# Placement of the mirror-preparation units in the TensorEngine's issue order during prompt attention

A Trainium2 kernel in raw Bass, reviewed for correctness before it was run.

## The reference

~~~python
import functools
import jax, jax.numpy as jnp
from jax import lax
import numpy as np
D_MODEL = 1024
BATCH = 1
SEQ = 1024
DEPTH = 1
DEC_BATCH = 8
DEC_SEQ = 1
PAST_LEN = 8192
PAGE_SIZE = 128
POOL_WIDTH = D_MODEL // 2
POOL_WINDOWS = (2, 4, 8, 16)
N_POOL_GROUPS = len(POOL_WINDOWS)
POOL_GROUP_DIM = POOL_WIDTH // N_POOL_GROUPS
POOL_STATE_LEN = max(POOL_WINDOWS) - 1
N_HEADS = 8
QK_NOPE_DIM = 64
QK_ROPE_DIM = 32
QK_HEAD_DIM = QK_NOPE_DIM + QK_ROPE_DIM
V_HEAD_DIM = 64
MLA_WIDTH = N_HEADS * V_HEAD_DIM
Q_LORA_RANK = 384
KV_LORA_RANK = 256
MIX_WIDTH = POOL_WIDTH + MLA_WIDTH
IN_WIDTH = POOL_WIDTH + Q_LORA_RANK + KV_LORA_RANK + QK_ROPE_DIM
D_FF = 2816
CONV_WIDTH = 3
CONV_STATE_LEN = CONV_WIDTH - 1
ROPE_BASE = 10000.0
RMS_EPS = 1e-6
Q_BLOCK = 128
kernel_name = "hymba_pool_mla_convffn_step"
def rms_norm(x, g):
    xf = x.astype(jnp.float32)
    y = xf * lax.rsqrt(jnp.mean(xf * xf, axis=-1, keepdims=True) + RMS_EPS)
    return (y * g.astype(jnp.float32)).astype(x.dtype)
def rope_angles(pos):
    inv = ROPE_BASE ** (-jnp.arange(0, QK_ROPE_DIM, 2, dtype=jnp.float32) / QK_ROPE_DIM)
    ang = pos.astype(jnp.float32)[:, None] * inv[None, :]
    return jnp.cos(ang), jnp.sin(ang)
def apply_rope(x, cos, sin):
    x1, x2 = jnp.split(x.astype(jnp.float32), 2, axis=-1)
    return jnp.concatenate([x1 * cos - x2 * sin, x2 * cos + x1 * sin], axis=-1).astype(x.dtype)
def qk_gain(g):
    g_pe = g[QK_NOPE_DIM:]
    return jnp.concatenate([g[:QK_NOPE_DIM], g_pe, g_pe])
def mla_queries(c_q, pos, g_q_a, w_uq, g_qn):
    c_q = rms_norm(c_q, g_q_a)
    q = (c_q @ w_uq).reshape(c_q.shape[:2] + (N_HEADS, QK_HEAD_DIM))
    cos, sin = rope_angles(pos)
    q_pe = apply_rope(q[..., QK_NOPE_DIM:], cos[:, None, :], sin[:, None, :])
    q = jnp.concatenate([q[..., :QK_NOPE_DIM], q_pe], axis=-1)
    return rms_norm(q, qk_gain(g_qn))
def mla_latents(c_kv_raw, k_pe_raw, pos, g_kv_a):
    ckv = rms_norm(c_kv_raw, g_kv_a)
    cos, sin = rope_angles(pos)
    return ckv, apply_rope(k_pe_raw, cos, sin)
def mla_keys(ckv, kpe, w_uk, g_kn):
    k_nope = jnp.einsum('btc,chd->bthd', ckv, w_uk)
    k_pe = jnp.broadcast_to(kpe[:, :, None, :], k_nope.shape[:3] + (QK_ROPE_DIM,)).astype(k_nope.dtype)
    return rms_norm(jnp.concatenate([k_nope, k_pe], axis=-1), qk_gain(g_kn))
def mla_attend_prompt(q, ckv, kpe, w_uk, w_uv, g_kn):
    B, S = q.shape[:2]
    k = mla_keys(ckv, kpe, w_uk, g_kn).astype(jnp.float32)
    ckv_f = ckv.astype(jnp.float32)
    w_uv_f = w_uv.astype(jnp.float32)
    n_blocks = S // Q_BLOCK
    q_blocks = q.astype(jnp.float32).reshape(B, n_blocks, Q_BLOCK, N_HEADS, QK_HEAD_DIM).transpose(1, 0, 2, 3, 4)
    starts = jnp.arange(n_blocks, dtype=jnp.int32) * Q_BLOCK
    key_pos = jnp.arange(S, dtype=jnp.int32)
    scale = QK_HEAD_DIM ** -0.5
    def block(args):
        qb, start = args
        s = jnp.einsum('bqhd,bkhd->bhqk', qb, k) * scale
        q_pos = start + jnp.arange(Q_BLOCK, dtype=jnp.int32)
        s = jnp.where(key_pos[None, :] <= q_pos[:, None], s, -jnp.inf)
        p = jax.nn.softmax(s, axis=-1)
        ctx = jnp.einsum('bhqk,bkc->bqhc', p, ckv_f)
        return jnp.einsum('bqhc,chv->bqhv', ctx, w_uv_f)
    out = lax.map(block, (q_blocks, starts))
    return out.transpose(1, 0, 2, 3, 4).reshape(B, S, MLA_WIDTH).astype(q.dtype)
def mla_attend_sample(q, ckv_new, kpe_new, cache_ckv, cache_kpe, page_table, w_uk, w_uv, g_kn):
    B, Sq = q.shape[:2]
    qf = q.astype(jnp.float32)
    scale = QK_HEAD_DIM ** -0.5
    def update(carry, ckv_blk, kpe_blk, mask):
        m, l, acc = carry
        k = mla_keys(ckv_blk, kpe_blk, w_uk, g_kn).astype(jnp.float32)
        s = jnp.einsum('bqhd,bkhd->bhqk', qf, k) * scale
        if mask is not None:
            s = jnp.where(mask, s, -jnp.inf)
        m_new = jnp.maximum(m, jnp.max(s, axis=-1))
        alpha = jnp.exp(m - m_new)
        p = jnp.exp(s - m_new[..., None])
        l = l * alpha + jnp.sum(p, axis=-1)
        acc = acc * alpha[..., None] + jnp.einsum('bhqk,bkc->bhqc', p, ckv_blk.astype(jnp.float32))
        return (m_new, l, acc)
    init = (jnp.full((B, N_HEADS, Sq), -jnp.inf, jnp.float32),
            jnp.zeros((B, N_HEADS, Sq), jnp.float32),
            jnp.zeros((B, N_HEADS, Sq, KV_LORA_RANK), jnp.float32))
    def page_step(carry, phys):
        return update(carry, cache_ckv[phys], cache_kpe[phys], None), None
    carry, _ = lax.scan(page_step, init, page_table.T)
    causal = jnp.arange(Sq)[None, :] <= jnp.arange(Sq)[:, None]
    m, l, acc = update(carry, ckv_new, kpe_new, causal[None, None])
    ctx = acc / l[..., None]
    out = jnp.einsum('bhqc,chv->bqhv', ctx, w_uv.astype(jnp.float32))
    return out.reshape(B, Sq, MLA_WIDTH).astype(q.dtype)
def pool_mix(u, prefix, pos, w_pool, s_pool):
    B, S = u.shape[:2]
    P = POOL_STATE_LEN
    buf = jnp.concatenate([prefix.astype(u.dtype), u], axis=1)
    bf = buf.astype(jnp.float32)
    cs = jnp.concatenate([jnp.zeros((B, 1, POOL_WIDTH), jnp.float32), jnp.cumsum(bf, axis=1)], axis=1)
    end = cs[:, P + 1:P + 1 + S]
    diffs = []
    for g, w in enumerate(POOL_WINDOWS):
        ch = slice(g * POOL_GROUP_DIM, (g + 1) * POOL_GROUP_DIM)
        win = end[..., ch] - cs[:, P + 1 - w:P + 1 - w + S, ch]
        cnt = jnp.minimum(w, pos + 1).astype(jnp.float32)[None, :, None]
        diffs.append(win / cnt - bf[:, P:, ch])
    d = jnp.stack(diffs, axis=2)
    y = jnp.einsum('bsgc,gcd->bsgd', d, w_pool.astype(jnp.float32)).reshape(B, S, POOL_WIDTH)
    return (y * s_pool.astype(jnp.float32)).astype(u.dtype), buf[:, -P:]
def causal_dwconv(u, prefix, w, b):
    S = u.shape[1]
    buf = jnp.concatenate([prefix.astype(u.dtype), u], axis=1)
    y = b
    for k in range(CONV_WIDTH):
        y = y + buf[:, k:k + S] * w[k]
    return y, buf[:, -CONV_STATE_LEN:]
def trunk_layer(x, pos, pool_prefix, conv_prefix, attend, lp):
    h = rms_norm(x, lp['g_mix'])
    proj = h @ lp['w_in']
    u_pool, c_q, c_kv, k_pe = jnp.split(
        proj, [POOL_WIDTH, POOL_WIDTH + Q_LORA_RANK, POOL_WIDTH + Q_LORA_RANK + KV_LORA_RANK], axis=-1)
    pool_out, pool_state = pool_mix(u_pool, pool_prefix, pos, lp['w_pool'], lp['s_pool'])
    q = mla_queries(c_q, pos, lp['g_q_a'], lp['w_uq'], lp['g_qn'])
    ckv, kpe = mla_latents(c_kv, k_pe, pos, lp['g_kv_a'])
    attn_out = attend(q, ckv, kpe)
    g_out = lp['g_out']
    mixed = jnp.concatenate([rms_norm(pool_out, g_out[:POOL_WIDTH]),
                             rms_norm(attn_out, g_out[POOL_WIDTH:])], axis=-1)
    x = x + mixed @ lp['w_o']
    h2 = rms_norm(x, lp['g_ffn'])
    gate, conv_state = causal_dwconv(h2 @ lp['w_gate'], conv_prefix, lp['conv_w'], lp['conv_b'])
    x = x + (jax.nn.silu(gate) * (h2 @ lp['w_up'])) @ lp['w_down']
    return x, ckv, kpe, pool_state, conv_state
def setup_inputs(seed: int = 0) -> dict:
    key = jax.random.key(seed)
    ks = jax.random.split(key, 32)
    n_pages = PAST_LEN // PAGE_SIZE
    n_phys = (DEC_BATCH * n_pages * 5) // 4
    f32 = jnp.float32
    def nrm(k, shape, scale):
        return jax.random.normal(k, shape, f32) * scale
    def gain(k, shape):
        return 1.0 + 0.05 * jax.random.normal(k, shape, f32)
    perm = jax.random.permutation(ks[0], n_phys)[:DEC_BATCH * n_pages]
    return {
        "x_prompt": nrm(ks[1], (BATCH, SEQ, D_MODEL), 1.0),
        "x_sample": nrm(ks[2], (DEC_BATCH, DEC_SEQ, D_MODEL), 1.0),
        "cache_ckv": nrm(ks[3], (DEPTH, n_phys, PAGE_SIZE, KV_LORA_RANK), 1.0),
        "cache_kpe": nrm(ks[4], (DEPTH, n_phys, PAGE_SIZE, QK_ROPE_DIM), 1.0),
        "state_pool": nrm(ks[5], (DEPTH, DEC_BATCH, POOL_STATE_LEN, POOL_WIDTH), 1.0),
        "state_conv": nrm(ks[6], (DEPTH, DEC_BATCH, CONV_STATE_LEN, D_FF), 1.0),
        "page_table": perm.reshape(DEC_BATCH, n_pages).astype(jnp.int32),
        "g_mix": gain(ks[7], (DEPTH, D_MODEL)),
        "w_in": nrm(ks[8], (DEPTH, D_MODEL, IN_WIDTH), D_MODEL ** -0.5),
        "g_q_a": gain(ks[9], (DEPTH, Q_LORA_RANK)),
        "w_uq": nrm(ks[10], (DEPTH, Q_LORA_RANK, N_HEADS * QK_HEAD_DIM), Q_LORA_RANK ** -0.5),
        "g_qn": gain(ks[11], (DEPTH, QK_NOPE_DIM + QK_ROPE_DIM // 2)),
        "g_kv_a": gain(ks[12], (DEPTH, KV_LORA_RANK)),
        "w_uk": nrm(ks[13], (DEPTH, KV_LORA_RANK, N_HEADS, QK_NOPE_DIM), KV_LORA_RANK ** -0.5),
        "g_kn": gain(ks[14], (DEPTH, QK_NOPE_DIM + QK_ROPE_DIM // 2)),
        "w_uv": nrm(ks[15], (DEPTH, KV_LORA_RANK, N_HEADS, V_HEAD_DIM), KV_LORA_RANK ** -0.5),
        "w_pool": nrm(ks[16], (DEPTH, N_POOL_GROUPS, POOL_GROUP_DIM, POOL_GROUP_DIM), POOL_GROUP_DIM ** -0.5),
        "s_pool": gain(ks[17], (DEPTH, POOL_WIDTH)),
        "g_out": gain(ks[18], (DEPTH, MIX_WIDTH)),
        "w_o": nrm(ks[19], (DEPTH, MIX_WIDTH, D_MODEL), MIX_WIDTH ** -0.5),
        "g_ffn": gain(ks[20], (DEPTH, D_MODEL)),
        "w_gate": nrm(ks[21], (DEPTH, D_MODEL, D_FF), D_MODEL ** -0.5),
        "w_up": nrm(ks[22], (DEPTH, D_MODEL, D_FF), D_MODEL ** -0.5),
        "conv_w": nrm(ks[23], (DEPTH, CONV_WIDTH, D_FF), CONV_WIDTH ** -0.5),
        "conv_b": nrm(ks[24], (DEPTH, D_FF), 0.02),
        "w_down": nrm(ks[25], (DEPTH, D_FF, D_MODEL), D_FF ** -0.5),
    }
def reference(x_prompt, x_sample, cache_ckv, cache_kpe, state_pool, state_conv, page_table,
              g_mix, w_in, g_q_a, w_uq, g_qn, g_kv_a, w_uk, g_kn, w_uv, w_pool, s_pool,
              g_out, w_o, g_ffn, w_gate, w_up, conv_w, conv_b, w_down):
    B, S = x_prompt.shape[:2]
    past_len = page_table.shape[1] * PAGE_SIZE
    pos_prompt = jnp.arange(S, dtype=jnp.int32)
    pos_sample = past_len + jnp.arange(x_sample.shape[1], dtype=jnp.int32)
    yp, ys = x_prompt, x_sample
    ckv_p_l, kpe_p_l, pool_p_l, conv_p_l = [], [], [], []
    ckv_s_l, kpe_s_l, pool_s_l, conv_s_l = [], [], [], []
    for l in range(DEPTH):
        lp = {
            'g_mix': g_mix[l], 'w_in': w_in[l], 'g_q_a': g_q_a[l], 'w_uq': w_uq[l], 'g_qn': g_qn[l],
            'g_kv_a': g_kv_a[l], 'w_pool': w_pool[l], 's_pool': s_pool[l], 'g_out': g_out[l],
            'w_o': w_o[l], 'g_ffn': g_ffn[l], 'w_gate': w_gate[l], 'w_up': w_up[l],
            'conv_w': conv_w[l], 'conv_b': conv_b[l], 'w_down': w_down[l],
        }
        attend_p = functools.partial(mla_attend_prompt, w_uk=w_uk[l], w_uv=w_uv[l], g_kn=g_kn[l])
        pool0 = jnp.zeros((B, POOL_STATE_LEN, POOL_WIDTH), x_prompt.dtype)
        conv0 = jnp.zeros((B, CONV_STATE_LEN, D_FF), x_prompt.dtype)
        yp, ckv_p, kpe_p, pool_p, conv_p = trunk_layer(yp, pos_prompt, pool0, conv0, attend_p, lp)
        attend_s = functools.partial(mla_attend_sample, cache_ckv=cache_ckv[l], cache_kpe=cache_kpe[l],
                                     page_table=page_table, w_uk=w_uk[l], w_uv=w_uv[l], g_kn=g_kn[l])
        ys, ckv_s, kpe_s, pool_s, conv_s = trunk_layer(ys, pos_sample, state_pool[l], state_conv[l], attend_s, lp)
        ckv_p_l.append(ckv_p); kpe_p_l.append(kpe_p); pool_p_l.append(pool_p); conv_p_l.append(conv_p)
        ckv_s_l.append(ckv_s); kpe_s_l.append(kpe_s); pool_s_l.append(pool_s); conv_s_l.append(conv_s)
    new_ckv_prompt = jnp.stack(ckv_p_l)
    new_kpe_prompt = jnp.stack(kpe_p_l)
    new_pool_prompt = jnp.stack(pool_p_l)
    new_conv_prompt = jnp.stack(conv_p_l)
    new_ckv_sample = jnp.stack(ckv_s_l)
    new_kpe_sample = jnp.stack(kpe_s_l)
    new_pool_sample = jnp.stack(pool_s_l)
    new_conv_sample = jnp.stack(conv_s_l)
    return (yp, ys, new_ckv_prompt, new_kpe_prompt, new_pool_prompt, new_conv_prompt,
            new_ckv_sample, new_kpe_sample, new_pool_sample, new_conv_sample)
_drawn_inputs = setup_inputs
def setup_inputs(seed=0):
    import zlib
    import numpy as np
    out = dict(_drawn_inputs(seed))
    spreads = {}
    factors = {'conv_b': 7.269}
    for name, (base, spread) in spreads.items():
        noise = np.random.default_rng([zlib.crc32(name.encode()), seed]).standard_normal(out[name].shape)
        drawn = base * np.exp(spread * noise) if base else spread * noise
        out[name] = __import__('jax').numpy.asarray(drawn.astype(out[name].dtype))
    for name, factor in factors.items():
        out[name] = (out[name] * factor).astype(out[name].dtype)
    return out
~~~

## The kernel before

This version passed the check below.

Parts that the change does not touch are left out, as marked.

~~~python
from contextlib import ExitStack
import math
import numpy as np
import concourse.bass as bass
from concourse import mybir
F32 = mybir.dt.float32
F32R = mybir.dt.float32r
I32 = mybir.dt.int32
ALU = mybir.AluOpType
ACT = mybir.ActivationFunctionType
AX = mybir.AxisListType
P = 128
D = 1024
DC = D // P
SEQ = 1024
NB = 8
PAST = 8192
PAGE = 128
TOK = SEQ + NB
NT = SEQ // P + 1
PT = NT - 1
PW = D // 2
WINDOWS = (2, 4, 8, 16)
HIST = max(WINDOWS) - 1
NH, DN, DR, DV = 8, 64, 32, 64
DH = DN + DR
HR = DR // 2
RQ = 384
RK = 256
INW = PW + RQ + RK + DR
MIX = PW + NH * DV
FF = 2816
FC = FF // P
EPS = 1e-6
SCALE = DH ** -0.5
ROPE_BASE = 10000.0
MASKED = -3.0e38
PAGES = PAST // PAGE
# ... lines 39 to 41 left out
class Semaphores:
    def __init__(self):
        self.taken = []
    def alloc(self, nc, name):
        self.taken.append(nc.alloc_semaphore(name))
# ... lines 47 to 51 left out
SEMAPHORES = Semaphores()
class Ctx:
    def __init__(self, nc, stack, tag):
        self.nc, self.stack, self.tag = nc, stack, tag
    def sb(self, name, shape, dt=F32, side="left"):
        return self.stack.enter_context(self.nc.sbuf_tensor(f"{self.tag}_{name}", shape, dt, side=side))
    def at(self, name, shape, dt, offset):
        return self.nc.alloc_sbuf_tensor_at(f"{self.tag}_{name}", shape, dt, offset=offset)
    def ps(self, name, shape, dt=F32):
        return self.stack.enter_context(self.nc.psum_tensor(f"{self.tag}_{name}", shape, dt))
    def sem(self, name):
        return SEMAPHORES.alloc(self.nc, f"{self.tag}_{name}")
POST = [(0, 1, 0) for _ in range(NT)]
# ... lines 65 to 82 left out
def inputs_and_heads(nc, io, keep):
    WB = 4
    ORDER = [PT] + list(range(PT))
    LAG = 3
    STATE_AT = 4
# ... lines 88 to 525 left out
class Heads:
    HALF = 512
# ... lines 528 to 820 left out
    def queries_lo(self, dve):
        nc = self.nc
        G = 4 * DH
# ... lines 824 to 834 left out
    def vector(self, dve):
# ... lines 836 to 861 left out
        def scale_heads(i):
# ... lines 863 to 873 left out
            Q, K = self.Q(i), self.K(i)
# ... lines 875 to 917 left out
                                     ALU.mult))
        step(nc.vector.tensor_tensor(prod, keep.q_s[:], k_nat[0:NB, b], ALU.mult))
        step(nc.vector.tensor_reduce(keep.s_own[:], prod, AX.X, ALU.add))
    def gpsimd(self, pool):
        nc, keep, q_nat, rot = self.nc, self.keep, self.q_nat, self.rot
        step = Steps(pool, self.pool_step)
        def rotate(i):
            pool.wait_ge(self.q_scaled, i + 1)
            a, b_ = q_nat[:, i % 2, :, DN:DN + HR], q_nat[:, i % 2, :, DN + HR:DH]
            cos = keep.cos[:, i:i + 1, :].to_broadcast([P, NH, HR])
            sin = keep.sin[:, i:i + 1, :].to_broadcast([P, NH, HR])
            nc.gpsimd.tensor_tensor(rot[:, 0], a, cos, ALU.mult)
            nc.gpsimd.tensor_tensor(rot[:, 1], b_, sin, ALU.mult)
            nc.gpsimd.tensor_tensor(rot[:, 2], b_, cos, ALU.mult)
            step(nc.gpsimd.tensor_tensor(rot[:, 3], a, sin, ALU.mult))
            nc.gpsimd.tensor_tensor(a, rot[:, 0], rot[:, 1], ALU.subtract)
            nc.gpsimd.tensor_tensor(b_, rot[:, 2], rot[:, 3], ALU.add).then_inc(self.rotated, 1)
            pool.wait_ge(self.rotated, i + 1)
        for i in range(NT):
            rotate(i)
BIG, NONE, SIGN, SQUARE, LOG, GUESS, NORM, ARM, STEP, BETA, COEF = range(11)
def attend_prompt(nc, io, keep):
    with ExitStack() as stack:
        c = Ctx(nc, stack, "at")
        causal = keep.causal
        probs = c.sb("probs", [P, 4 * 512])
        pT = c.sb("pT", [P, 2, 2, SEQ])
        nmax = c.sb("nmax", [P, 4])
        total = c.sb("total", [P, 4])
        inv = c.sb("inv", [P, 4])
        S = c.ps("S", [P, 4 * 512])
        T = c.ps("T", [P, 2, 512])
        O = c.ps("O", [P, 2, 512])
        scored, masked, maxed, exped, normed = (c.sem(n) for n in ("scored", "masked", "maxed", "exped", "normed"))
        inverted = c.sem("inverted")
        turned, kept = c.sem("turned"), c.sem("kept")
        mixed, out_kept = c.sem("mixed"), c.sem("out_kept")
        mirror_step, norm_guessed, arm_made, arm_guessed, mirror_made = (
            c.sem("mirror_step"), c.sem("norm_guessed"), c.sem("arm_made"), c.sem("arm_guessed"), c.sem("mirror_made"))
        reflect_step, reflected = c.sem("reflect_step"), c.sem("reflected")
        row_stored, mirror_logged = c.sem("row_stored"), c.sem("mirror_logged")
        stat = [keep.mirror[:, n, :] for n in range(COEF + 1)]
        row_in, made_step, w_made, w_hi_set, q_stored, ckv_zeroed, ckv_in = (
            c.sem(n) for n in ("row_in", "made_step", "w_made", "w_hi_set", "q_stored", "ckv_zeroed", "ckv_in"))
        w_ukT = [c.at(f"w_ukT{n}", [DN, NH, P], F32, keep.dead + 4 * D + 8 * D * n) for n in range(2)]
        mirrorT = c.at("mirrorT", [DN, NH, NB], F32, keep.dead + 40 * D)
        mine, off = (keep.scratch[:, n * NB * NH:(n + 1) * NB * NH].rearrange("p (b h) -> p b h", h=NH) for n in range(2))
        items = [(hp, PT - 1 - i if hp % 2 else i, e) for hp in range(NH // 2) for i in range(PT)
                 for e in range(2)]
        start, before, holder, at = [], [], [-1] * 4, 0
        for n, (hp, i, e) in enumerate(items):
            banks = 1 + i // 4
            at += at % banks
            used = [(at + k) % 4 for k in range(banks)]
            start.append(used[0] * 512)
            before.append(max(holder[k] for k in used))
            for k in used:
                holder[k] = n
            at += banks
        follows = [next((m for m in range(len(items)) if before[m] > n), len(items)) for n in range(len(items))]
        span = lambda n, a, z: slice(start[n] + a, start[n] + z)
        REFLECT_AT = (8, 10, 12, 14)
        AFTER = {20: ("w", 0), 22: ("w", 1), 24: ("w", 2), 26: ("w", 3), 38: ("q", 0),
                 42: ("a", 0), 43: ("a", 1), 44: ("a", 2), 45: ("a", 3)}
        units, first_unit, end_unit, normed_at, number = [], [], [], [], {}
        for n, (hp, i, e) in enumerate(items):
            first_unit.append(len(units))
            units += [(n, a, min(4, i + 1 - a)) for a in range(0, i + 1, 4)]
            end_unit.append(len(units))
            if n in AFTER:
                number[AFTER[n]] = len(units)
                units.append(AFTER[n])
        for u in units:
            normed_at.append((normed_at[-1] if normed_at else 0) + (len(u) == 3))
        MIXED = 4
        block = stack.enter_context(nc.Block(no_gpsimd_drain=True))
        @block.sync
        def _(sp):
            sp.dma_start(keep.mixed_dram[:, 0:4, :], keep.mixT[:, 0:4, :]).then_inc(keep.mixed_stored, 16)
            for hp in range(NH // 2):
                sp.wait_ge(out_kept, PT * (hp + 1))
                sp.dma_start(keep.mixed_dram[:, 4 + hp, 0:SEQ], keep.mixT[:, 4 + hp, 0:SEQ]).then_inc(keep.mixed_stored, 16)
        @block.gpsimd
        def _(pool):
            step = Steps(pool, mirror_step)
            first = keep.v_row[:, :, 0]
            gather(nc, io, keep, 0, (0,))
            nc.gpsimd.memset(keep.ckv_s[:], 0.0).then_inc(ckv_zeroed, 1)
            pool.wait_ge(ckv_zeroed, 1)
            pool.dma_start(keep.ckv_s[0:NB, :], io["new_ckv_sample"][0, :, 0, :]).then_inc(ckv_in, 16)
            pool.dma_start(keep.q_dram.rearrange("b (h d) -> b h d", h=NH), keep.q_s[:, :, DN:DH]).then_inc(q_stored, 16)
            step(nc.gpsimd.memset(keep.s_new[:], MASKED))
            step(nc.gpsimd.tensor_scalar(off, keep.own[:], 1.0, -MASKED, ALU.subtract, ALU.mult))
            step(nc.gpsimd.tensor_tensor(mine, keep.own[:], keep.s_own[:].unsqueeze(1).to_broadcast([NB, NB, NH]),
                                         ALU.mult))
            nc.gpsimd.tensor_tensor(keep.s_new[0:NB], mine, off, ALU.add)
            pool.wait_ge(norm_guessed, 1)
            step(newton_rsqrt(nc.gpsimd, step, stat[STEP], stat[SQUARE], stat[GUESS], stat[LOG]))
            step(nc.gpsimd.tensor_tensor(stat[NORM], stat[SQUARE], stat[STEP], ALU.mult))
            step(nc.gpsimd.tensor_scalar(stat[SIGN], stat[SIGN], 2.0, -1.0, ALU.mult, ALU.add))
            step(nc.gpsimd.tensor_tensor(stat[ARM], stat[SIGN], first, ALU.mult))
            step(nc.gpsimd.tensor_tensor(stat[ARM], stat[ARM], stat[NORM], ALU.add))
            step(nc.gpsimd.tensor_tensor(stat[STEP], stat[SIGN], stat[NORM], ALU.mult))
            step(nc.gpsimd.tensor_tensor(first, first, stat[STEP], ALU.add))
            step(nc.gpsimd.tensor_tensor(stat[COEF], stat[STEP], stat[BIG], ALU.mult))
            step(nc.gpsimd.tensor_scalar(stat[COEF], stat[COEF], -1.0, None, ALU.mult))
            nc.gpsimd.tensor_tensor(stat[ARM], stat[ARM], stat[NORM], ALU.mult).then_inc(arm_made, 1)
            pool.wait_ge(arm_guessed, 1)
            step(nc.gpsimd.tensor_tensor(stat[STEP], stat[ARM], stat[GUESS], ALU.mult))
            step(nc.gpsimd.tensor_scalar(stat[STEP], stat[STEP], 1.0, -2.0, ALU.mult, ALU.add))
            step(nc.gpsimd.tensor_tensor(stat[BETA], stat[STEP], stat[GUESS], ALU.mult))
            nc.gpsimd.tensor_tensor(keep.w_row, keep.v_row, stat[BETA].unsqueeze(2).to_broadcast([NB, NH, DN]), ALU.mult)\
              .then_inc(mirror_made, 1)
            pool.wait_ge(mirror_made, 1)
            pool.dma_start(keep.w_dram.rearrange("b (h d) -> b h d", h=NH), keep.w_row).then_inc(row_stored, 16)
            pool.dma_start(keep.coef_dram, stat[COEF]).then_inc(row_stored, 16)
            pool.wait_ge(row_stored, 32)
            pool.dma_start(keep.w_mirror, row_broadcast(keep.w_dram[0:1, :], NH * DN)).then_inc(row_in, 16)
            pool.dma_start(keep.coef[:].rearrange("p b h -> p (b h)"), row_broadcast(keep.coef_dram, NB * NH))\
              .then_inc(row_in, 16)
            pool.wait_ge(row_in, 32)
            pool.wait_ge(kept, number["a", 3] + 1)
            for ck in range(2):
                nc.gpsimd.tensor_tensor(keep.fresh[:, 0, ck, :].rearrange("p (h d) -> p h d", h=NH),
                                        keep.w_mirror.rearrange("p (h d) -> p h d", h=NH),
                                        keep.u[:, ck, 0, :].unsqueeze(2).to_broadcast([P, NH, DN]), ALU.mult)\
                  .then_inc(made_step, 1)
                pool.wait_ge(made_step, ck + 1)
                nc.gpsimd.tensor_tensor(keep.fresh[:, 0, ck, :], keep.fresh[:, 0, ck, :], keep.w_uk[:, ck, :], ALU.add)\
                  .then_inc(w_made, 1)
            for ck in range(2):
                pool.wait_ge(w_hi_set, ck + 1)
                nc.gpsimd.tensor_tensor(keep.w_lo[:, 0, ck, :], keep.fresh[:, 0, ck, :],
                                        keep.w_hi[:, 0, ck, :].bitcast(F32), ALU.subtract)
            pool.wait_ge(ckv_in, 16)
            pool.wait_ge(q_stored, 16)
        @block.tensor
        def _(pe):
            def score(n):
                hp, i, e = items[n]
                if before[n] >= 0:
                    pe.wait_ge(exped, before[n] + 1)
                h = 2 * hp + e
                for a in range(0, (i + 1) * P, 512):
                    z = min((i + 1) * P, a + 512)
                    last = nc.tensor.matmul(S[:, span(n, a, z)], keep.qT[:, h, i * P:(i + 1) * P], keep.kT[:, h, a:z],
                                            start=True, stop=True)
                last.then_inc(scored, 1)
            def prepare(u):
                what, k = units[u]
                pe.wait_ge(kept, u - 1)
                t = T[:, u % 2, :]
                if what == "w":
                    for j in range(4):
                        h, ck = divmod(4 * k + j, 2)
                        last = nc.tensor.transpose(t[0:DN, j * P:(j + 1) * P], keep.w_uk[:, ck, h * DN:(h + 1) * DN],
                                                   keep.ident[:])
                elif what == "q":
                    pe.wait_ge(arm_made, 1)
                    for h in range(NH):
                        last = nc.tensor.transpose(t[0:DN, h * NB:(h + 1) * NB], keep.v_row[:, h, :],
                                                   keep.ident[0:NB, 0:NB])
                else:
                    pe.wait_ge(kept, number["q", 0] + 1)
                    for ck in range(2):
                        for h in range(2 * k, 2 * k + 2):
                            last = nc.tensor.matmul(t[:, (2 * ck + h % 2) * NB:(2 * ck + h % 2 + 1) * NB], w_ukT[ck][:, h, :],
                                                    mirrorT[:, h, :], start=True, stop=True)
                last.then_inc(turned, 1)
            def turn(n):
                for u in range(first_unit[n], end_unit[n]):
                    _, a, m = units[u]
                    pe.wait_ge(normed, normed_at[u])
                    if u >= 2:
                        pe.wait_ge(kept, u - 1)
                    for j in range(m):
                        last = nc.tensor.transpose(T[:, u % 2, j * P:(j + 1) * P],
                                                   probs[:, span(n, (a + j) * P, (a + j + 1) * P)], keep.ident[:])
                    last.then_inc(turned, 1)
            def mix(s):
                hp, i, _ = items[2 * s]
                pe.wait_ge(kept, end_unit[2 * s + 1])
                if s >= 2:
                    pe.wait_ge(out_kept, s - 1)
                for k in range(i + 1):
                    for e in range(2):
                        h = 2 * hp + e
                        last = nc.tensor.matmul(O[e * DV:(e + 1) * DV, s % 2, 0:P], keep.v[:, k, h * DV:(h + 1) * DV],
                                                pT[:, s % 2, e, k * P:(k + 1) * P], start=(k == 0), stop=(k == i))
                last.then_inc(mixed, 1)
            issued = before.index(0)
            for n in range(issued):
                score(n)
            for n in range(len(items)):
                for m in range(issued, follows[n]):
                    score(m)
                issued = follows[n]
                if n % MIXED == 0 and n >= MIXED:
                    for s in range((n - MIXED) // 2, n // 2):
                        mix(s)
                turn(n)
                if n in AFTER:
                    prepare(end_unit[n])
            for s in range((len(items) - MIXED) // 2, len(items) // 2):
                mix(s)
        @block.vector
        def _(dve):
            step = Steps(dve, reflect_step)
            def reflect(part):
                q = keep.q_s[:, :, 0:DN]
                big, none, ge = (keep.mirror[:, n, :] for n in (BIG, NONE, SIGN))
                if part == 0:
                    step(nc.vector.tensor_reduce(big, q, AX.X, ALU.max, apply_absolute_value=True))
                    step(nc.vector.tensor_scalar(none, big, 1e-30, None, ALU.is_lt))
                    step(nc.vector.tensor_tensor(ge, big, none, ALU.add))
                elif part == 1:
                    step(nc.vector.reciprocal(ge, ge))
                    step(nc.vector.tensor_tensor(keep.v_row, q, ge.unsqueeze(2).to_broadcast([NB, NH, DN]), ALU.mult))
                elif part == 2:
                    step(nc.vector.tensor_tensor(keep.v_row[:, :, 0], keep.v_row[:, :, 0], none, ALU.add))
                    step(nc.vector.tensor_scalar(ge, keep.v_row[:, :, 0], 0.0, None, ALU.is_ge))
                    step(nc.vector.tensor_tensor(keep.w_row, keep.v_row, keep.v_row, ALU.mult))
                else:
                    nc.vector.tensor_reduce(keep.mirror[:, SQUARE, :], keep.w_row, AX.X, ALU.add).then_inc(reflected, 1)
            def peak(n):
                _, i, _ = items[n]
                dve.wait_ge(scored, n + 1)
                diag = S[:, span(n, i * P, (i + 1) * P)]
                nc.vector.tensor_tensor(diag, diag, causal[:], ALU.add).then_inc(masked, 1)
                dve.wait_ge(masked, n + 1)
                if n >= 4:
                    dve.wait_ge(exped, n - 3)
                nc.vector.tensor_reduce(nmax[:, n % 4:n % 4 + 1], S[:, span(n, 0, (i + 1) * P)], AX.X, ALU.max,
                                        negate=True).then_inc(maxed, 1)
            def norm(n):
                _, i, _ = items[n]
                dve.wait_ge(exped, n + 1)
                b = slice(n % 4, n % 4 + 1)
                nc.vector.reciprocal(inv[:, b], total[:, b]).then_inc(inverted, 1)
                dve.wait_ge(inverted, n + 1)
                for u in range(first_unit[n], end_unit[n]):
                    _, a, m = units[u]
                    p = probs[:, span(n, a * P, (a + m) * P)]
                    nc.vector.tensor_scalar(p, p, inv[:, b], None, ALU.mult).then_inc(normed, 1)
            dve.wait_ge(keep.mask_in, 16)
            peak(0)
            for n in range(len(items)):
                if n + 1 < len(items):
                    peak(n + 1)
                norm(n)
                if n in REFLECT_AT:
                    reflect(REFLECT_AT.index(n))
        def keep_unit(u):
            n, a, m = units[u]
            return (pT[:, (n // 2) % 2, n % 2, a * P:(a + m) * P], T[:, u % 2, 0:m * P])
        @block.scalar
        def _(act):
            def exp(n):
                _, i, _ = items[n]
                act.wait_ge(maxed, n + 1)
                if before[n] >= 0:
                    act.wait_ge(turned, end_unit[before[n]])
                b, cols = slice(n % 4, n % 4 + 1), span(n, 0, (i + 1) * P)
                nc.scalar.activation(probs[:, cols], S[:, cols], ACT.Exp, bias=nmax[:, b], accum_out=total[:, b])\
                  .then_inc(exped, 1)
            def keep_p(n):
                if n % 2 == 0 and n >= 4:
                    act.wait_ge(mixed, n // 2 - 1)
                for u in range(first_unit[n], end_unit[n]):
                    act.wait_ge(turned, u + 1)
                    dst, src = keep_unit(u)
                    nc.scalar.activation(dst, src, ACT.Copy).then_inc(kept, 1)
            def keep_out(s):
                hp, i, _ = items[2 * s]
                act.wait_ge(mixed, s + 1)
                nc.scalar.activation(keep.mixT[:, 4 + hp, i * P:(i + 1) * P], O[:, s % 2, 0:P], ACT.Copy)\
                  .then_inc(out_kept, 1)
            def guess_norm():
                act.wait_ge(reflected, 1)
                nc.scalar.activation(stat[LOG], stat[SQUARE], ACT.Ln).then_inc(mirror_logged, 1)
                act.wait_ge(mirror_logged, 1)
                nc.scalar.activation(stat[GUESS], stat[LOG], ACT.Exp, scale=-0.5).then_inc(norm_guessed, 1)
            def guess_inverse():
                act.wait_ge(arm_made, 1)
                nc.scalar.activation(stat[LOG], stat[ARM], ACT.Ln).then_inc(mirror_logged, 1)
                act.wait_ge(mirror_logged, 2)
                nc.scalar.activation(stat[GUESS], stat[LOG], ACT.Exp, scale=-1.0).then_inc(arm_guessed, 1)
            def keep_prepared(u):
                what, k = units[u]
                act.wait_ge(turned, u + 1)
                t = T[:, u % 2, :]
                if what == "w":
                    for ck in range(2):
                        last = nc.scalar.activation(w_ukT[ck][:, 2 * k:2 * k + 2, :],
                                                    t[0:DN].rearrange("p (a c k) -> p a c k", a=2, c=2)[:, :, ck, :], ACT.Copy)
                elif what == "q":
                    last = nc.scalar.activation(mirrorT[:].rearrange("p h b -> p (h b)"), t[0:DN, 0:NH * NB], ACT.Copy)
                else:
                    last = nc.scalar.activation(keep.u[:, :, :, 2 * k:2 * k + 2],
                                                t[:, 0:4 * NB].rearrange("p (c h b) -> p c b h", c=2, h=2), ACT.Copy)
                last.then_inc(kept, 1)
            def split_w(ck):
                act.wait_ge(w_made, ck + 1)
                nc.scalar.activation(keep.w_hi[:, 0, ck, :], keep.fresh[:, 0, ck, :], ACT.Copy).then_inc(w_hi_set, 1)
            exp(0)
            ahead = 1
            for n in range(len(items)):
                m = min(n + 2, len(items) - 1)
                for k in range(ahead, (m if items[m][1] < 4 else min(n + 1, m)) + 1):
                    exp(k)
                    ahead = k + 1
                if n in (55, 57):
                    split_w((n - 55) // 2)
                if n == 16:
                    guess_norm()
                if n == 30:
                    guess_inverse()
                keep_p(n)
                if n in AFTER:
                    keep_prepared(end_unit[n])
                if n % 2 == 1 and n >= MIXED:
                    keep_out((n - MIXED) // 2)
            for s in range((len(items) - MIXED) // 2, len(items) // 2):
                keep_out(s)
CHUNK = P * 8
CHUNKS = PAST // CHUNK
TILES = PAST // P
PAIRS = TILES // 2
WIDE = NH * DN
RING = CHUNKS * 3 // 2
RAWS = (TILES + 1) * NH
CELLS = RAWS + 2 * TILES * NH + TILES
EXTRA = 2 * D - CELLS
XS = 3
HALF_AT = tuple(n for n in range(19, PAIRS) if n != 28)
FRESH_AT, SUM_AT, HI_AT, LO_AT = (17, 20), (18, 21), (20, 23), (22, 25)
FOLD_AT, HEADS_AT, TURN_AT = 3, 4, 6
TOP_AT, PEAK_AT, SPREAD_AT, TOTAL_AT, CTX_AT = 9, 11, 13, 17, 21
MEAN_AT, RAW_AT, NORM_AT, OWN_AT, SHIFT_AT = 1, 2, 4, 5, 13
GATHER_AT = {20: (0, 1), 22: (2,), 23: (3,), 25: (4,), 27: (5,), 28: (6,), 30: (7,)}
PRODUCT_LAG = 2
def gather(nc, io, keep, b, chunks):
    par = b % 2
    for n in chunks:
        s = par * CHUNKS + n
        if b >= 1 and n >= RING - CHUNKS:
            freed = (b - 1) * CHUNKS + n - (RING - CHUNKS) + 1
            nc.gpsimd.wait_ge(keep.kpe_squared, freed)
            nc.gpsimd.wait_ge(keep.product_made, 4 * freed)
        at = bass.IndirectOffsetOnAxis(ap=keep.index[:, b * CHUNKS + n:b * CHUNKS + n + 1], axis=0)
        for dst, name in ((keep.kpe_ring[:, (b * CHUNKS + n) % RING, :], "cache_kpe"), (keep.lat[par][n], "cache_ckv")):
            rows = io[name][0].rearrange("n (s k) c -> (n s) (k c)", k=8)
            nc.gpsimd.indirect_dma_start(dst, None, rows, at).then_inc(keep.slot_in[s], 16)
def cache_and_merge(nc, io, keep):
    START, PACE = 36, 7
    with ExitStack() as stack:
        c = Ctx(nc, stack, "ca")
        slot_in = keep.slot_in
        lat, kpe = keep.lat, keep.kpe_ring
        w_hi, w_lo, fresh = keep.w_hi, keep.w_lo, keep.fresh
        near, wide, early, late = nc.sbuf_base, keep.dead, keep.dead + 16 * D, keep.dead + 28 * D
        w_o_hi = c.at("w_o_hi", [P, DC, D], F32R, near)
        w_o_lo = c.at("w_o_lo", [P, DC, D], F32R, late)
        probs = c.at("probs", [P, TILES + 1, NH], F32, near + 32 * D)
        assert near + 32 * D + 4 * (TILES + 1) * NH <= wide
        m1 = c.at("m1", [P, DC, P], F32, early)
        m1_lo = c.at("m1_lo", [P, DC, P], F32R, early)
        m0 = c.at("m0", [P, DC, P], F32, early + 4 * D)
        m0_lo = c.at("m0_lo", [P, DC, P], F32R, early + 4 * D)
        msq = c.at("msq", [P, 2, 4, P], F32, early + 8 * D)
        split = late + 32 * D
        hi = c.at("hi", [P, 2, 2, 2, P], F32R, split)
        lo = c.at("lo", [P, 2, 2, 2, P], F32R, split + 4 * D)
        m = (m0, m1, c.at("m2", [P, DC, P], F32, wide))
        m_lo = (m0_lo, m1_lo, c.at("m2_lo", [P, DC, P], F32R, wide))
        m1_hi = c.at("m1_hi", [P, DC, P], F32R, wide + 4 * D)
        x = [c.at(f"x{n}", [P, D], F32, (wide + 8 * D, wide + 12 * D, split)[n]) for n in range(XS)]
        h2 = c.at("h2", [P, D], F32, split + 4 * D)
        small = split + 8 * D
        m_hi = (c.at("m0_hi", [P, DC, P], F32R, small), m1_hi)
        w_raw = [c.at(f"w_raw{n}", [P, D // 2], F32, small + 4 * D + 2 * D * n) for n in range(2)]
        assert 8 * D <= 4 * (EXTRA + CELLS)
        top_of = [small + 4 * EXTRA]
        def after(name, shape):
            n = 4 * int(np.prod(shape[1:]))
            top_of.append(top_of[-1] + (n + 31) // 32 * 32)
            return c.at(name, shape, F32, top_of[-2])
        cells = after("cells", [P, 2, CELLS])
        cut = [0, RAWS, RAWS + TILES * NH, RAWS + 2 * TILES * NH, CELLS]
        raw, rot, ss = (cells[:, :, cut[n]:cut[n + 1]].rearrange("p a (t h) -> p a t h", h=NH) for n in range(3))
        kss = cells[:, :, cut[3]:cut[4]]
        product_at = top_of[-1]
        ctx_turned = after("ctx_turned", [P, 2, P])
        merged = after("merged", [P, 2, P])
        squares_at = top_of[-1]
        kpe_sq = after("kpe_sq", [P, 8, DR])
        head_rows = after("head_rows", [P, TILES, NH])
        products = [c.at(f"product{n}", [P, 2 * NH, DR], F32, at) for n, at in enumerate((product_at, squares_at + 4 * 8 * DR))]
        q_row = [c.at("q_row_even", [P, NH * DR], F32, small)[:], keep.q_row_odd[:]]
        assert 4 * NH * DR <= 4 * EXTRA
        guess, tmp = (keep.w_uv[:, n, :].rearrange("p (t h) -> p t h", h=NH) for n in range(2))
        top = after("top", [P, NH])
        top_all = after("top_all", [P, NH])
# ... lines 1321 to 1337 left out
        KS = banks[:, 0:4, :].rearrange("p (t a) n -> p t a n", a=2)
        KK, SQ = KS[:, :, 0, :], KS[:, :, 1, :]
        TT, KP, CT = banks[:, 4:6, :], banks[:, 6, :], banks[:, 7, :]
        topT, spread = CT[0:NH, RK:RK + P], CT[:, RK + P:RK + P + NH]
        OUT, T = KS, TT
        SS = KP[:, 0:2 * P].rearrange("p (a n) -> p a n", a=2)
        F = CT[:, NB * NH:NB * NH + P].rearrange("p (b c h) -> p b c h", b=NB, c=2)
        L, OT, O = CT[:, 0:NB * NH], CT[:, 0:4 * NB], CT[0:NB, :]
# ... lines 1346 to 1454 left out
        PARTS = ((0, TILES * 3 // 4), (TILES * 3 // 4, TILES))
# ... lines 1456 to 2053 left out
class GateAndUp:
# ... lines 2055 to 2170 left out
    def vector(self, dve, first_lo, second_w_lo):
        nc, keep = self.nc, self.keep
        LINKS = 5
# ... lines 2174 to 2239 left out
class Down:
    TILE3 = 3
    RUNS = ((0, 3), (3, 6), (6, 8))
    PASSES = len(RUNS)
    DECODE = 1
    QUARTERS, QD = 4, D // 4
    GROUP = 2
    RING = 6
    NEW = [(a, min(a + 4, FC)) for a in range(0, FC, 4)]
    NEW_AT = {2: (0, 1), 3: (2, 3), 4: (4, 5)}
    MULTIPLIED = FC + 2
# ... lines 2251 to 2289 left out
    def sync(self, sp):
        RING = self.RING
# ... lines 2292 to 2493 left out
def program(nc, io):
    with ExitStack() as stack:
# ... lines 2496 to 2498 left out
        keep.slot_in = [nc.alloc_semaphore(f"keep_slot_in{n}") for n in range(2 * CHUNKS)]
        keep.mixed_stored = nc.alloc_semaphore("keep_mixed_stored")
        keep.mixed_dram = nc.dram_tensor("mixed_scratch", (P, MIX // P, TOK), F32, kind="Internal").ap()
        keep.w_dram = nc.dram_tensor("mirror_scratch", (NB, NH * DN), F32, kind="Internal").ap()
        keep.coef_dram = nc.dram_tensor("coef_scratch", (NB, NH), F32, kind="Internal").ap()
        keep.q_dram = nc.dram_tensor("rotary_scratch", (NB, NH * DR), F32, kind="Internal").ap()
        keep.x_dram = nc.dram_tensor("x_scratch", (NT, P, D), F32, kind="Internal").ap()
# ... lines 2506 to 2580 left out
_OUTS = [
# ... lines 2582 to 2607 left out
def kernel(**inputs):
# ... lines 2609 to 2612 left out
    for name, a in {**inputs, **constants()}.items():
        a = np.ascontiguousarray(a)
        arrays[f"in_{name}"] = a
        io[name] = nc.dram_tensor(f"in_{name}", a.shape, mybir.dt.from_np(a.dtype), kind="ExternalInput").ap()
    for name, shape in _OUTS:
        io[name] = nc.dram_tensor(f"out_{name}", shape, F32, kind="ExternalOutput").ap()
# ... lines 2619 to 2622 left out
~~~

## The change

The TensorEngine interleaves prompt attention with small side units that transpose `w_uk`, transpose the mirror row and form `keep.u`. This version issues each side unit one item later. It now comes after the next item's scores and any due output mix, and just before the next item's probability transposes. The critical scores and mixes are thus queued ahead of the side work, while the `T` banks are still used in the same unit order.

~~~diff
--- before.py
+++ after.py
@@ -1114,11 +1114,11 @@
                 issued = follows[n]
                 if n % MIXED == 0 and n >= MIXED:
                     for s in range((n - MIXED) // 2, n // 2):
                         mix(s)
+                if n - 1 in AFTER:
+                    prepare(end_unit[n - 1])
                 turn(n)
-                if n in AFTER:
-                    prepare(end_unit[n])
             for s in range((len(items) - MIXED) // 2, len(items) // 2):
                 mix(s)
         @block.vector
         def _(dve):
~~~

## The check

The check is the build for the chip, then a run in the instruction-level simulator with its race detector on. The run must end, and the outputs must be finite and agree with the reference within bounds. The ways it can end:

A. it passes
B. a data race: two accesses to the same memory (SBUF, PSUM or DRAM) that nothing orders, a PSUM bank conflict among them
C. a semaphore race: a wait that different increments can meet, or an increment or clear that is not ordered with a wait and can change what the wait sees
D. deadlock or hang: instructions wait on each other for ever, whether the build finds the cycle, the simulator stops, or the run times out
E. NaN or inf turns up in an output or on the way
F. wrong values: finite, but they differ from the reference by more than the check allows
G. a read of memory that was never written or still holds another tile's data, or an access out of bounds
H. the build refuses the kernel: no space, an operand or instruction that the hardware rules do not allow, or a check of the builder such as low-precision accumulation
I. the chip stops the program with an error

## The review, before the run

The change moves instructions in one engine's stream only. The risk is therefore in waits that relied on the old order.

**Unit numbering and T banks.** `prepare(end_unit[n - 1])` runs before `turn(n)`, and `first_unit[n]` is `end_unit[n-1] + 1`. Units still reach `turned` in index order. Both paths wait for `kept >= u - 1` before writing `T[:, u % 2]`, so a bank is rewritten only after ACT has copied its previous unit. Safe.

**Scores ahead of prepare.** At iteration n+1, `score(m)` waits for `exped` of at most n+2. ACT issues `exp(n+1)` no later than its iteration n, before `keep_p(n)` and `keep_prepared`. That `exp` needs `turned >= end_unit[before[n+1]]`, which excludes the side unit at that index when `before[n+1]` is n. No cycle here.

**Side-unit inputs.** The "q" unit waits for `arm_made`. The "a" units wait for `kept >= number["q", 0] + 1`. All `w` units still precede the "q" unit. GpSimd waits for `kept >= number["a", 3] + 1`, which a later issue only delays. Safe.

**Mix ahead of prepare.** This place deserves the least trust. `mix` runs when `n % MIXED == 0`, with MIXED = 4. A delayed unit falls behind a mix when n-1 is in `AFTER` and n is a multiple of 4. The delayed iterations are 21, 23, 25, 27, 39, 43, 44, 45 and 46. Only 44 is a multiple of 4, from the entry `43: ("a", 1)`.

Iteration 44 on the PE calls `mix(20)`, then `mix(21)`, then `prepare(end_unit[43])`.

- There are 24 units per head pair without side units. Two head pairs give 48, and the four "w" units make 52. Items 32 to 43 add 16, and the units after 38 and 42 add 2. So `end_unit[43]` is 70, and unit 70 is ("a", 1).
- `mix(21)` waits for `kept >= end_unit[43]`, which is 70. `keep_p(43)` copies units 68 and 69 and brings `kept` to 70. This wait can be met.
- `mix(21)` also waits through `pe.wait_ge(out_kept, s - 1)`, so `out_kept >= 20`. The twentieth increment is `keep_out(19)`.
- ACT calls `keep_out((n - MIXED) // 2)` at odd n, and (43 - 4) // 2 = 19. After iteration 41 `out_kept` is 19, so the twentieth increment belongs to ACT iteration 43.
- In ACT iteration 43 the order is `keep_p(43)`, `keep_prepared(end_unit[43])`, then `keep_out(19)`. `keep_prepared(70)` executes `act.wait_ge(turned, u + 1)`, so it needs `turned >= 71`.
- `turned` is 70 after `turn(43)`. The 71st increment comes from `prepare(70)`, which now stands behind `mix(21)` in the PE stream.

The PE waits for `keep_out(19)`. ACT waits for `prepare(70)` before it can reach `keep_out(19)`. Both streams are in order here and no other engine increments either semaphore, so the cycle cannot break. In the earlier order `prepare(70)` closed iteration 43, ahead of the mixes, and ACT could go on.

The Trainium skill's "Debugging Trainium Hangs" page lists an unsatisfiable set of semaphore waits first among the usual causes of kernel-level hangs. That fits this case.

**Could something else fail first?** Delayed units before item 43 meet no mix: 20, 22, 24, 26, 38 and 42 are followed by 21, 23, 25, 27, 39 and 43. Their reads and writes keep the same semaphore guards, so no new race appears before the stall. Shapes, dtypes, access patterns and numerics are unchanged, so a build refusal, NaN or wrong values have no new source.

Chances: A 3%, B 2%, C 1%, D 91%, E 0.5%, F 1%, G 0.5%, H 0.5%, I 0.5%.

Forecast: D

## The result

The version deadlocked.

~~~text
DeadlockException: Deadlock detected!
simulate(): machine quiescent with 52 timeline(s) still parked — deadlock:
  core 0 I-3207: parked on SemWait { wait: SyncWait { sync_type: semaphore, id: 195, ant_name: Some("at_out_kept"), wait_mode: sem_ge_imm, wait_value: Some(24), wait_reg: None }, receive_overhead_ns: 0 }
  core 0 I-3271: parked on SemWait { wait: SyncWait { sync_type: semaphore, id: 193, ant_name: Some("at_kept"), wait_mode: sem_ge_imm, wait_value: Some(77), wait_reg: None }, receive_overhead_ns: 35 }
  core 0 I-3273: parked on DeviceAcquire { device: Engine { engine: Pool, component: WAIT_STAGE }, role: OTHER, parts: DeviceParts { mask: 65535, mode: 0 } }
  core 0 I-3274: parked on DeviceAcquire { device: Engine { engine: Pool, component: WAIT_STAGE }, role: OTHER, parts: DeviceParts { mask: 65535, mode: 0 } }
  core 0 I-3276: parked on DeviceAcquire { device: Engine { engine: Pool, component: WAIT_STAGE }, role: OTHER, parts: DeviceParts { mask: 65535, mode: 0 } }
  core 0 I-3278: parked on DeviceAcquire { device: Engine { engine: Pool, component: WAIT_STAGE }, role: OTHER, parts: DeviceParts { mask: 65535, mode: 0 } }
  core 0 I-3280: parked on DeviceAcquire { device: Engine { engine: Pool, component: WAIT_STAGE }, role: OTHER, parts: DeviceParts { mask: 65535, mode: 0 } }
  core 0 I-3282: parked on DeviceAcquire { device: Engine { engine: Pool, component: WAIT_STAGE }, role: OTHER, parts: DeviceParts { mask: 65535, mode: 0 } }
  core 0 I-3962: parked on DeviceAcquire { device: Engine { engine: PE, component: WAIT_STAGE }, role: OTHER, parts: DeviceParts { mask: 65535, mode: 0 } }
  core 0 I-3962: parked on SemWait { wait: SyncWait { sync_type: semaphore, id: 195, ant_name: Some("at_out_kept"), wait_mode: sem_ge_imm, wait_value: Some(20), wait_reg: None }, receive_overhead_ns: 29 }
  core 0 I-3963: parked on DeviceAcquire { device: Engine { engine: PE, component: WAIT_STAGE }, role: OTHER, parts: DeviceParts { mask: 65535, mode: 0 } }
  core 0 I-3964: parked on DeviceAcquire { device: Engine { engine: PE, component: WAIT_STAGE }, role: OTHER, parts: DeviceParts { mask: 65535, mode: 0 } }
  core 0 I-3965: parked on DeviceAcquire { device: Engine { engine: PE, component: WAIT_STAGE }, role: OTHER, parts: DeviceParts { mask: 65535, mode: 0 } }
  core 0 I-3966: parked on DeviceAcquire { device: Engine { engine: PE, component: WAIT_STAGE }, role: OTHER, parts: DeviceParts { mask: 65535, mode: 0 } }
  core 0 I-3967: parked on DeviceAcquire { device: Engine { engine: PE, component: WAIT_STAGE }, role: OTHER, parts: DeviceParts { mask: 65535, mode: 0 } }
[cut]
~~~

## The repair

A later version passed the same check. Against the failing version:

~~~diff
--- before.py
+++ after.py
@@ -1106,23 +1106,23 @@
                                                 pT[:, s % 2, e, k * P:(k + 1) * P], start=(k == 0), stop=(k == i))
                 last.then_inc(mixed, 1)
             issued = before.index(0)
             for n in range(issued):
                 score(n)
             for n in range(len(items)):
                 for m in range(issued, follows[n]):
                     score(m)
                 issued = follows[n]
+                if n - 1 in AFTER:
+                    prepare(end_unit[n - 1])
                 if n % MIXED == 0 and n >= MIXED:
                     for s in range((n - MIXED) // 2, n // 2):
                         mix(s)
-                if n - 1 in AFTER:
-                    prepare(end_unit[n - 1])
                 turn(n)
             for s in range((len(items) - MIXED) // 2, len(items) // 2):
                 mix(s)
         @block.vector
         def _(dve):
             step = Steps(dve, reflect_step)
             def reflect(part):
                 q = keep.q_s[:, :, 0:DN]
                 big, none, ge = (keep.mirror[:, n, :] for n in (BIG, NONE, SIGN))
~~~

## Which parts matter

Each of these was run through the same check:

- only the part of the repair at lines 1115 to 1115 (from `if n % MIXED == 0 and n >= MIXED:`) of the failing version: failed with a data race ("PsumBankConflict: PSUM bank conflict (core 0): Activation READ(at_T) and the earlier PE WRITE(at_T) both use PSUM bank 4, partitions 0-31, and nothing orders them: the earlier instruction is PE instruction #1447 and engine Activation is only synchronized with PE instructions through #1443. Two engines may not access one 2048-byte PSUM bank within the same 32-partition quadrant at the same time, reads included and whether or not their bytes overlap (here partitions 0-63 on PE and 0-63 on Activation): the bank is one single-ported RAM per partition and the")
- only the part of the repair at lines 1118 to 1119 (from `if n - 1 in AFTER:`) of the failing version: deadlocked, as before

## Why

The fault is the new place of `prepare(end_unit[n - 1])`: behind the mixes of the same iteration instead of ahead of them.

**Which unit is affected.** Mixes run where `n % MIXED == 0`, with `MIXED = 4`. The delayed units are issued at n = 21, 23, 25, 27, 39, 43, 44, 45 and 46, so only n = 44 puts one behind mixes.

That unit is `("a", 1)`, keyed to item 43. The first 32 items give 48 units and the four "w" units bring 52. Items 32 to 43 add 16, and the side units after 38 and 42 add two. So `end_unit[43]` is 70.

**PE order at n = 44:** scores, `mix(20)`, `mix(21)`, `prepare(70)`, `turn(44)`. `mix(21)` executes `pe.wait_ge(out_kept, s - 1)`, which is `out_kept >= 20`.

**ACT order at n = 43:** `keep_p(43)`, `keep_prepared(70)`, `keep_out(19)`. After `turn(43)`, `turned` is 70. `keep_prepared(70)` executes `act.wait_ge(turned, u + 1)`, which asks for 71, and only `prepare(70)` makes that increment. The twentieth `out_kept` increment is `keep_out(19)`, which comes later in the same ACT iteration.

**The cycle.** On the PE, the waiter `mix(21)` stands ahead of the holder `prepare(70)`. On ACT, the waiter `keep_prepared(70)` stands ahead of the holder `keep_out(19)`. `mix(21)` waits for `keep_out(19)`, which cannot run until `prepare(70)` does.

**The tool's lines agree.**
- `at_out_kept` with value 20, with PE instructions held behind it, can only be `mix(21)`.
- `at_out_kept` with value 24 is the sync engine's `PT * (hp + 1)` for hp = 2.
- `at_kept` with value 77 is GpSimd's `number["a", 3] + 1`. Continuing the count puts that unit at 76.

The last two are victims of the stall. The visible log does not show ACT's own wait; that side rests on the code.

**The repair** puts the same two lines between the scores and the mixes. At n = 44, `prepare(70)` needs `kept >= 69`, which `keep_p(43)` supplies, and it waits on no mix. `turned` reaches 71 and ACT goes on to `keep_out(19)`. That needs `mixed >= 20`, already met because `mix(19)` was issued at n = 40. `mix(21)` can then start. The cycle is gone, so this is a cure.

**Both parts are needed, as the runs show.**
- With the insertion alone, each delayed unit is issued twice. The second copy finds `kept >= u - 1` already met and writes `T[:, u % 2]` while ACT, released by the first copy's `turned`, may be reading it. That fits the reported conflict between a PE write and an Activation read of `at_T`. Partitions 0-63 match a unit that uses `t[0:DN]`, a "w" or "q" one.
- With the removal alone, no side unit is issued. By the code, units 34 and 39 are then missing, so `turned` stops at 38 after `turn(22)`, while `turn(23)` needs `kept >= 39`. This would be an earlier, different deadlock. Its log is not shown.

The evidence does not settle whether the delayed placement gains any time.

## On a chip

It would hang on a chip as well: ACT and the PE would each wait on a semaphore that only a later instruction of the other raises. This rests on the code and on the Trainium skill's "TensorE: Matmul & The Clock Gate" page, which says matmuls keep program order (only weight loads are pulled ahead) and ScalarE's queue is strict FIFO. No chip run is shown.

## The review in hindsight

The review was right, in both letter and place. The deciding step was listing the delayed iterations and testing each against the mix condition: "Only 44 is a multiple of 4, from the entry `43: ("a", 1)`." That reduced nine moved units to one.

It then wrote out both engines' order around that point with actual semaphore values: `out_kept >= 20` on the PE, `turned >= 71` on ACT, and `keep_out(19)` behind `keep_prepared(70)`. The value 20 appears in the tool's message for `at_out_kept`.

It also did not stop at the first wait of `mix(21)`. It found that `kept >= 70` can be met and went on to the second wait, which cannot.

One statement is looser than the code: `first_unit[n]` is `end_unit[n-1] + 1` only where n - 1 is in `AFTER`. The argument uses it only there, so nothing depends on the slip.

## What to carry to other kernels

When work is moved later in one engine's in-order stream, list everything it now stands behind, and take every wait of those instructions. For each wait, find the increment that meets it and see whether the engine making that increment must first wait for the moved work.

Check this for every trip with real numbers, since a periodic condition may meet the moved work only once: here one of nine units caused the stall. A move is a removal and an insertion together; in the runs above, either half alone failed, one with a PSUM bank conflict and one with a deadlock.
